# A change to a kernel

A Trainium2 kernel in Tile for eight cores. Each change is traced through the code before it is run; then its result is given, and at the end why.

## The inputs

From the reference program:

~~~python
D_MODEL = 1024
BATCH = 1
SEQ = 512
DEPTH = 1
SSD_D_INNER = 1024
SSD_HEAD_DIM = 64
SSD_HEADS = SSD_D_INNER // SSD_HEAD_DIM
SSD_GROUPS = 2
SSD_STATE = 128
SSD_CONV = 4
SSD_CHUNK = 128
SSD_CONV_DIM = SSD_D_INNER + 2 * SSD_GROUPS * SSD_STATE
ATTN_HEAD_DIM = 128
ATTN_HEADS_PER_GROUP = 4
DILATED_GROUPS = ((128, 1), (512, 4), (2048, 16))
ATTN_HEADS = ATTN_HEADS_PER_GROUP * len(DILATED_GROUPS)
ATTN_WIDTH = ATTN_HEADS * ATTN_HEAD_DIM
ATTN_OUT_WIDTH = ATTN_HEADS_PER_GROUP * ATTN_HEAD_DIM
POOL_WINDOWS = (2, 4, 8, 16)
POOL_WIDTH = 1024
POOL_GROUP_WIDTH = POOL_WIDTH // len(POOL_WINDOWS)
N_BRANCHES = 3
D_FF = 4 * D_MODEL
EPS = 1e-6
IN_SIZES = (SSD_D_INNER, SSD_CONV_DIM, SSD_HEADS, ATTN_WIDTH, ATTN_WIDTH, ATTN_WIDTH, POOL_WIDTH, N_BRANCHES * D_MODEL)
IN_WIDTH = SSD_D_INNER + SSD_CONV_DIM + SSD_HEADS + 3 * ATTN_WIDTH + POOL_WIDTH + N_BRANCHES * D_MODEL
kernel_name = "hybrid_ssd_dilattn_pool_gated"
_drawn_inputs = setup_float32
def setup_float32(seed: int = 0) -> dict:
    key = jax.random.key(0)
    ks = jax.random.split(key, 24)
    n = jax.random.normal
    L, D = DEPTH, D_MODEL
    u01 = jax.random.uniform(ks[9], (L, SSD_HEADS))
    dt0 = jnp.exp(u01 * (math.log(0.1) - math.log(0.001)) + math.log(0.001))
    return {
        "x": n(ks[0], (BATCH, SEQ, D), jnp.float32),
        "c": n(ks[1], (BATCH, D), jnp.float32),
        "w_ada": n(ks[2], (L, D, 6 * D)) * D ** -0.5,
        "b_ada": n(ks[3], (L, 6 * D)) * 0.01,
        "norm1_w": 1.0 + 0.05 * n(ks[4], (L, D)),
        "norm2_w": 1.0 + 0.05 * n(ks[5], (L, D)),
        "w_in": n(ks[6], (L, D, IN_WIDTH)) * D ** -0.5,
        "conv_w": n(ks[7], (L, SSD_CONV, SSD_CONV_DIM)) * SSD_CONV ** -0.5,
        "conv_b": n(ks[8], (L, SSD_CONV_DIM)) * 0.01,
        "dt_bias": dt0 + jnp.log(-jnp.expm1(-dt0)),
        "a_log": jnp.log(jax.random.uniform(ks[10], (L, SSD_HEADS), minval=1.0, maxval=16.0)),
        "d_skip": 1.0 + 0.05 * n(ks[11], (L, SSD_HEADS)),
        "ssd_norm_w": 1.0 + 0.05 * n(ks[12], (L, SSD_D_INNER)),
        "w_ssd_out": n(ks[13], (L, SSD_D_INNER, D)) * SSD_D_INNER ** -0.5,
        "q_norm_w": 1.0 + 0.05 * n(ks[14], (L, ATTN_HEAD_DIM)),
        "k_norm_w": 1.0 + 0.05 * n(ks[15], (L, ATTN_HEAD_DIM)),
        "w_attn_out": n(ks[16], (L, ATTN_OUT_WIDTH, D)) * ATTN_OUT_WIDTH ** -0.5,
        "w_pool_mix": n(ks[17], (L, len(POOL_WINDOWS), POOL_GROUP_WIDTH, POOL_GROUP_WIDTH)) * POOL_GROUP_WIDTH ** -0.5,
        "pool_scale": 1.0 + 0.05 * n(ks[18], (L, POOL_WIDTH)),
        "w_pool_out": n(ks[19], (L, POOL_WIDTH, D)) * POOL_WIDTH ** -0.5,
        "w_out": n(ks[20], (L, D, D)) * D ** -0.5,
        "w_ff1": n(ks[21], (L, D, D_FF)) * D ** -0.5,
        "w_ff2": n(ks[22], (L, D_FF, D)) * D_FF ** -0.5,
    }
def setup_float32(seed=0):
    import zlib
    import numpy as np
    out = dict(_drawn_inputs(seed))
    spreads = {}
    factors = {'b_ada': 3.101,
     'conv_b': 8.0,
     'd_skip': 7.707,
     'ssd_norm_w': 3.972,
     'q_norm_w': 8.0,
     'k_norm_w': 8.0,
     'pool_scale': 3.813}
    for name, (base, spread) in spreads.items():
        noise = np.random.default_rng([zlib.crc32(name.encode()), seed]).standard_normal(out[name].shape)
        drawn = base * np.exp(spread * noise) if base else spread * noise
        out[name] = __import__('jax').numpy.asarray(drawn.astype(out[name].dtype))
    for name, factor in factors.items():
        out[name] = (out[name] * factor).astype(out[name].dtype)
    return out
def setup_inputs():
    return {k: jnp.asarray(v).astype(jnp.bfloat16) for k, v in setup_float32(0).items()}
~~~

## The kernel

This version passes the check below.

~~~python
import math
import ml_dtypes
import numpy as np
import concourse.bass as bass
from concourse import mybir
BF = mybir.dt.bfloat16
F32 = mybir.dt.float32
A = mybir.AluOpType
AF = mybir.ActivationFunctionType
AX = mybir.AxisListType
RG = [list(range(8))]
EPS = 1e-6
NEG = -1e30
DBG = None
def input_shard_spec():
    return {"w_pool_out": (None, None, ("core_a", "core_b", "hbm"))}
def _slopes(n):
    def pow2(k):
        start = 2.0 ** (-8.0 / k)
        return [start ** (i + 1) for i in range(k)]
    c = 2 ** math.floor(math.log2(n))
    s = pow2(n) if c == n else pow2(c) + pow2(2 * c)[0::2][: n - c]
    return np.sort(np.asarray(s, np.float32))[::-1].copy()
def _attn_dist():
    out = np.full((8, 128, 1280), NEG, np.float32)
    a = np.arange(128)[:, None]
    b = np.arange(128)[None, :]
    for r in range(8):
        p = r % 2
        for r2 in range(2):
            for q in range(2):
                for rho in range(2):
                    d = (4 * a + 2 * r2 + p) - (4 * b + 2 * rho + q)
                    c0 = r2 * 512 + (q * 2 + rho) * 128
                    out[r, :, c0:c0 + 128] = np.where((d >= 0) & (d <= 128), -d, NEG)
        d = 4 * (a - b)
        out[r, :, 1024:1152] = np.where(d >= 0, -d, NEG)
        out[r, :, 1152:1280] = np.where((d >= 0) & ((a - b) % 4 == 0), -d, NEG)
    return out.astype(ml_dtypes.bfloat16)
def _pool_band():
    out = np.zeros((8, 128, 272), np.float32)
    s = np.arange(128)[:, None]
    t = np.arange(128)[None, :]
    for r in range(8):
        w = 2 ** (r // 2 + 1)
        inw = (s <= t) & (s > t - w)
        cnt = np.minimum(t + 1, w)
        out[r, :, 0:128] = inw / cnt - (s == t)
        out[r, :, 128:256] = inw / w - (s == t)
        t16 = np.arange(16)[None, :]
        out[r, :, 256:272] = ((s - 128) > t16 - w) / w
    return out.astype(ml_dtypes.bfloat16)
def kernel(tc, ins, outs):
    nc = tc.nc
    PE, DVE, ACT, POOL, SP = nc.tensor, nc.vector, nc.scalar, nc.gpsimd, nc.sync
    def dbg(name, ap):
        if DBG is not None and name in DBG:
            d = nc.dram_tensor(name, list(ap.shape), ap.dtype)
            SP.dma_start(d[:], ap)
    ident_np = np.eye(128, dtype=np.float32)
    sidx = np.arange(128)
    tri_np = (sidx[:, None] <= sidx[None, :]).astype(np.float32)
    cf = nc.inline_tensor(np.ascontiguousarray(np.concatenate([tri_np, ident_np], 1)), name="cf32")
    cb = nc.inline_tensor(np.ascontiguousarray(np.concatenate(
        [ident_np, np.where(tri_np > 0, 0.0, NEG)], 1).astype(ml_dtypes.bfloat16)), name="cbf16")
    sel_np = np.zeros((24, 12, 128), np.float32)
    for j in range(8):
        sel_np[[j, j + 8, j + 16], j] = 1.0
    for j in range(4):
        sel_np[[j, j + 4], 8 + j] = 1.0
    csel = nc.inline_tensor(np.ascontiguousarray(sel_np.reshape(24, -1).astype(ml_dtypes.bfloat16)), name="csel")
    cdist = nc.inline_tensor(_attn_dist(), name="cdist")
    cslope = nc.inline_tensor(np.ascontiguousarray(_slopes(12).reshape(3, 4).T[np.arange(8) // 2]), name="cslope")
    cband = nc.inline_tensor(_pool_band(), name="cband")
    pid = nc.partition_id()
    g = pid // 4
    hi = pid // 2
    par = pid % 2
    bcs = hi % 2
    def dep(a, b, sync=True):
        cls = mybir.DependencyClass.Sync if sync else mybir.DependencyClass.NoSync
        tc.add_manual_dep(a.ins, b.ins.name, mybir.DependencyInfo(cls, mybir.DependencyReason.DATA), reason="order")
    with tc.sbuf_pool(name="sb", bufs=1) as sb, \
            tc.psum_pool(name="ps", bufs=6) as ps, tc.psum_pool(name="ps2", bufs=1) as ps2, \
            nc.allow_non_contiguous_dma(reason="small"), nc.allow_low_precision(reason="bf16"), \
            tc.manual_schedule(engines={mybir.EngineType.PE, mybir.EngineType.DVE, mybir.EngineType.Activation}):
        def pst(dtype=F32, n=512):
            return ps.tile([128, n], dtype, name="pst", tag="pst")
        c_sb = sb.tile([128, 8], BF, name="c_sb")
        SP.dma_start(c_sb[:], ins["c"][0].rearrange("(p k) -> p k", p=128))
        rowsA = sb.tile([56, 128], BF, name="rowsA")
        cb_sb = sb.tile([128, 256], BF, name="cb_sb")
        ACT.dma_start(cb_sb[:], cb[:])
        identb = cb_sb[:, 0:128]
        maskneg = cb_sb[:, 128:256]
        x_sb = sb.tile([128, 4, 1024], BF, name="x_sb", tag="t_x")
        xv = ins["x"][0].rearrange("(t p) d -> p t d", p=128)
        SP.dma_start(x_sb[:, 0], xv[:, 0])
        ACT.dma_start(x_sb[:, 1], xv[:, 1])
        ACT.dma_start(x_sb[:, 2], xv[:, 2])
        w_adaA = sb.tile([128, 8, 256], BF, name="w_adaA", tag="t_adaA")
        SP.dma_start(w_adaA[:], ins["w_ada"][0].rearrange("(p k) n -> p k n", p=128)[:, :, bass.ds(pid * 256, 256)])
        SP.dma_start(x_sb[:, 3], xv[:, 3])
        SP.dma_start(rowsA[0:48, :], ins["b_ada"][0].rearrange("(a b) -> a b", b=128))
        SP.dma_start(rowsA[48:56, :], ins["norm1_w"][0].rearrange("(a b) -> a b", b=128))
        wv = ins["w_in"][0].rearrange("(k p) n -> p k n", p=128)
        w4 = sb.tile([128, 4 * 1024 + 64], BF, name="w4", tag="t_w4")
        def w4s(slot):
            return w4[:, slot * 1024:(slot + 1) * 1024].rearrange("p (k n) -> p k n", k=8)
        w_dt = sb.tile([128, 8, 2], BF, name="w_dt")
        SP.dma_start(w_dt[:], wv[:, :, bass.ds(pid * 2 + 2560, 2)])
        w_bc = w4s(0)
        SP.dma_start(w_bc, wv[:, :, bass.ds(g * 128 + bcs * 256 + 2048, 128)])
        dtp_sb = sb.tile([128, 2, 2], BF, name="dtp_sb")
        SP.dma_start(dtp_sb[:, 0, :], ins["dt_bias"][0, bass.ds(pid * 2, 2)].partition_broadcast(128))
        SP.dma_start(dtp_sb[:, 1, :], ins["a_log"][0, bass.ds(pid * 2, 2)].partition_broadcast(128))
        cf_sb = sb.tile([128, 256], F32, name="cf_sb")
        SP.dma_start(cf_sb[:], cf[:])
        tri = cf_sb[:, 0:128]
        identf = cf_sb[:, 128:256]
        rowsB = sb.tile([78, 128], BF, name="rowsB")
        POOL.dma_start(rowsB[0:48, :], ins["conv_w"][0].rearrange("k (a b) -> (k a) b", b=128))
        POOL.dma_start(rowsB[48:60, :], ins["conv_b"][0].rearrange("(a b) -> a b", b=128))
        POOL.dma_start(rowsB[60:68, :], ins["norm2_w"][0].rearrange("(a b) -> a b", b=128))
        POOL.dma_start(rowsB[68:76, :], ins["ssd_norm_w"][0].rearrange("(a b) -> a b", b=128))
        POOL.dma_start(rowsB[76:77, :], ins["q_norm_w"][:, :])
        POOL.dma_start(rowsB[77:78, :], ins["k_norm_w"][:, :])
        rowsP = sb.tile([4, 256], BF, name="rowsP")
        POOL.dma_start(rowsP[:], ins["pool_scale"][0].rearrange("(a b) -> a b", b=256))
        dsk = sb.tile([128, 1], BF, name="dsk")
        for h in range(2):
            POOL.dma_start(dsk[h * 64:(h + 1) * 64, :], ins["d_skip"][0, bass.ds(pid * 2 + h, 1)].partition_broadcast(64))
        sel = sb.tile([24, 12, 128], BF, name="sel")
        SP.dma_start(sel[:], csel[:].rearrange("p (j m) -> p j m", j=12))
        dist = sb.tile([128, 1280], BF, name="dist", tag="t_mix")
        slope = sb.tile([128, 3], F32, name="slope")
        SP.dma_start(slope[:], cslope[bass.ds(pid, 1), :].squeeze(0).partition_broadcast(128))
        SP.dma_start(dist[:], cdist[bass.ds(pid, 1)].squeeze(0))
        ACT.preload_act_table_set("natural_log_exp_and_others")
        eps_sb = sb.tile([128, 1], F32, name="eps_sb")
        DVE.memset(eps_sb[:], EPS)
        nhalf = sb.tile([128, 12], F32, name="nhalf")
        DVE.memset(nhalf[:], -0.5)
        phalf = sb.tile([128, 4], F32, name="phalf")
        DVE.memset(phalf[:], 0.5)
        onesb = sb.tile([128, 1], BF, name="onesb")
        DVE.memset(onesb[:], 1.0)
        onesf = sb.tile([128, 128], F32, name="onesf")
        DVE.memset(onesf[:], 1.0)
        xw = sb.tile([128, 515], BF, name="xw")
        DVE.memset(xw[:, 0:3], 0.0)
        bcw = sb.tile([128, 2, 515], BF, name="bcw")
        DVE.memset(bcw[:, :, 0:3], 0.0)
        def gather(out, in_, pat, stream):
            with tc.collective(replica_groups=RG, shared_outs=[out], sems=1, stream=stream) as cc:
                (recv,) = cc.sems
                kw = {"rearrange": pat} if "R p S" in pat.split("->")[0] else {"repeat": pat}
                cc.remote_dma_broadcast_einops(out, in_, remote_sem=recv, **kw)
                cc.wait_inc(recv, 16, acquire=[out])
        GP = "R p f -> S p R f"
        wz = sb.tile([128, 512], BF, name="wz", tag="th", bufs=3)
        DVE.memset(wz[:], 0.0)
        wu_ps = pst()
        for _ in range(13):
            PE.matmul(wu_ps[:], lhsT=wz[:, 0:128], rhs=wz[:], start=True, stop=True)
        ce = sb.tile([128, 8], F32, name="ce")
        ACT.activation(ce[:], c_sb[:], AF.Exp, scale=-1.0)
        ss = sb.tile([128, 5], F32, name="ss")
        rs1 = sb.tile([128, 4], F32, name="rs1")
        xn = sb.tile([128, 4, 1024], BF, name="xn", tag="t_xn")
        colsA_ps = pst(BF, 1024)
        tps = [pst(BF, 1024) for _ in range(4)]
        jts = [sb.tile([128, 1024], BF, name=f"junk{t}", tag="junk", bufs=2) for t in range(2)]
        def rstd(c0, c1):
            ACT.activation(rs1[:, c0:c1], ss[:, c0:c1], AF.Ln, scale=1.0 / 1024, bias=eps_sb[:])
            ACT.activation(rs1[:, c0:c1], rs1[:, c0:c1], AF.Exp, scale=-0.5)
        DVE.scalar_tensor_tensor(jts[1][:], x_sb[:, 1], 1.0, x_sb[:, 1], op0=A.mult, op1=A.mult, accum_out=ss[:, 1:2])
        DVE.tensor_scalar(ce[:], ce[:], 1.0, None, op0=A.add)
        cr = sb.tile([128, 8], F32, name="cr")
        DVE.reciprocal(cr[:], ce[:])
        cond = sb.tile([128, 8], BF, name="cond")
        DVE.tensor_tensor(cond[:], c_sb[:], cr[:], op=A.mult)
        ACT.activation(jts[0][:], x_sb[:, 0], AF.Square, accum_out=ss[:, 0:1])
        rstd(0, 1)
        ACT.activation(jts[0][:], x_sb[:, 2], AF.Square, accum_out=ss[:, 2:3])
        rstd(1, 3)
        ACT.activation(jts[0][:, 0:512], x_sb[:, 3, 0:512], AF.Square, accum_out=ss[:, 3:4])
        colsA = sb.tile([128, 56], F32, name="colsA")
        mod_ps = pst()
        modA = sb.tile([128, 2], F32, name="modA")
        def xnorm(t, c0=0, c1=1024):
            DVE.tensor_scalar(xn[:, t, c0:c1], x_sb[:, t, c0:c1], rs1[:, t:t + 1], None, op0=A.mult)
        def xtr(t, ks):
            for k in ks:
                PE.transpose(tps[k // 2][:, (k % 2) * 512 + t * 128:(k % 2) * 512 + (t + 1) * 128],
                             xn[:, t, k * 128:(k + 1) * 128], identb)
        xnorm(0)
        xtr(0, range(8))
        PE.transpose(colsA_ps[:, 0:56], rowsA[:], identb[0:56, 0:56])
        for t in range(2):
            for k in range(8):
                PE.matmul(mod_ps[:, t:t + 1], lhsT=w_adaA[:, k, t * 128:(t + 1) * 128], rhs=cond[:, k:k + 1],
                          start=k == 0, stop=k == 7)
        xnorm(1)
        DVE.tensor_copy(colsA[:], colsA_ps[:, 0:56])
        modA_i = DVE.tensor_tensor(modA[:], mod_ps[:, 0:2], colsA[:, bass.ds(pid * 2, 2)], op=A.add)
        mods = sb.tile([128, 8, 2], F32, name="mods")
        gather(mods[:], modA[:], GP, "m")
        xtr(1, range(8))
        DVE.scalar_tensor_tensor(jts[1][:, 0:512], x_sb[:, 3, 512:1024], 1.0, x_sb[:, 3, 512:1024], op0=A.mult, op1=A.mult,
                                 accum_out=ss[:, 4:5])
        xnorm(2)
        xtr(2, range(8))
        DVE.tensor_tensor(ss[:, 3:4], ss[:, 3:4], ss[:, 4:5], op=A.add)
        rstd(3, 4)
        xnorm(3, 0, 512)
        xnorm(3, 512, 1024)
        xtr(3, range(8))
        nA = sb.tile([128, 2], F32, name="nA")
        ACT.activation(nA[:], dtp_sb[:, 1, :], AF.Exp)
        lds = []
        def ld(t, src, w=3):
            i_ = SP.dma_start(t, src)
            dep(i_, modA_i if len(lds) < w else lds[len(lds) - w])
            lds.append(i_)
        def wload(name, off, slot=None):
            if slot is None:
                t = sb.tile([128, 8, 128], BF, name=name)[:]
            else:
                t = w4s(slot)
            ld(t, wv[:, :, bass.ds(off, 128)])
            return t
        w_xs = wload("w_xs", pid * 128 + 1024, 1)
        w_qkv = sb.tile([128, 8, 9, 128], BF, name="w_qkv", tag="t_qkv")
        for j in range(9):
            ld(w_qkv[:, :, j, :], wv[:, :, bass.ds(hi * 128 + (2576 + 512 * j), 128)])
        w_z = wload("w_z", pid * 128, 2)
        w_u = wload("w_u", pid * 128 + 7184, 3)
        band = sb.tile([128, 272], BF, name="band")
        ld(band[:], cband[bass.ds(pid, 1)].squeeze(0))
        w_g = [wload(f"w_g{m}", pid * 128 + (8208 + 1024 * m)) for m in range(3)]
        w_adaB = sb.tile([128, 8, 512], BF, name="w_adaB", tag="t_adaB")
        ld(w_adaB[:], ins["w_ada"][0].rearrange("(p k) n -> p k n", p=128)[:, :, bass.ds(pid * 512 + 2048, 512)])
        w_mix = sb.tile([128, 8, 256], BF, name="w_mix", tag="t_mix")
        ld(w_mix[:], ins["w_pool_mix"][0].rearrange("g (ih p) o -> p (g ih) o", p=128))
        def oload(name, key, nk):
            t = sb.tile([128, nk, 128], BF, name=name)
            ld(t[:], ins[key][0].rearrange("(k p) n -> p k n", p=128)[:, :, bass.ds(pid * 128, 128)])
            return t
        w_po = sb.tile([128, 4, 2, 128], BF, name="w_po")
        ld(w_po[:], ins["w_pool_out"][0].rearrange("(g p o) n -> p g o n", p=128, o=2))
        w_so = oload("w_so", "w_ssd_out", 8)
        w_ao = oload("w_ao", "w_attn_out", 4)
        w_o = oload("w_o", "w_out", 8)
        w_f1 = sb.tile([128, 8, 512], BF, name="w_f1")
        f1v = ins["w_ff1"][0].rearrange("(k p) n -> p k n", p=128)
        for kk in range(2):
            ld(w_f1[:, kk * 4:kk * 4 + 4], f1v[:, kk * 4:kk * 4 + 4, bass.ds(pid * 512, 512)])
        w_f2 = sb.tile([128, 4, 1024], BF, name="w_f2")
        for jj in range(2):
            ld(w_f2[:, jj * 2:jj * 2 + 2], ins["w_ff2"][0, bass.ds(pid * 512 + jj * 256, 256), :].rearrange("(j p) n -> p j n", p=128))
        hT = sb.tile([128, 8, 512], BF, name="hT", tag="t_hT")
        al1 = sb.tile([128, 8], F32, name="al1")
        mflat = mods[:].rearrange("p r t -> p (r t)")
        DVE.scalar_tensor_tensor(al1[:], mflat[:, 8:16], 1.0, colsA[:, 48:56], op0=A.add, op1=A.mult)
        for k in range(8):
            src = tps[k // 2][:, (k % 2) * 512:(k % 2) * 512 + 512]
            if k not in (2, 4, 6):
                DVE.tensor_scalar(hT[:, k], src, al1[:, k:k + 1], mflat[:, k:k + 1], op0=A.mult, op1=A.add)
            else:
                ACT.activation(hT[:, k], src, AF.Identity, scale=al1[:, k:k + 1], bias=mflat[:, k:k + 1])
        dbg("d_hT", hT[:])
        abias = sb.tile([128, 2, 768], F32, name="abias", tag="t_ab")
        for m in (1, 2):
            for r2 in range(2):
                POOL.tensor_scalar(abias[:, r2, 384 + m * 128:512 + m * 128], dist[:, 896 + m * 128:1024 + m * 128], slope[:, m:m + 1], None,
                                   op0=A.mult)
        POOL.tensor_scalar(abias[:, 0, 0:512], dist[:, 0:512], slope[:, 0:1], None, op0=A.mult)
        cols_ps = pst(BF, 1024)
        PE.transpose(cols_ps[:, 0:78], rowsB[:], identb[0:78, 0:78])
        for o in range(2):
            PE.transpose(cols_ps[:, 78 + 4 * o:82 + 4 * o], rowsP[:, o:256:2], identb[0:4, 0:4])
        payb = sb.tile([128, 256], BF, name="payb")
        bc_ps = pst()
        for k in range(8):
            PE.matmul(bc_ps[:, 0:256], lhsT=w_bc[:, k],
                      rhs=hT[:, k, bass.ds(par, 256, step=2)].rearrange("p (a r) -> p r a", r=2), start=k == 0, stop=k == 7)
        ACT.copy(payb[:], bc_ps[:, 0:256])
        colsB = sb.tile([128, 86], F32, name="colsB")
        ACT.copy(colsB[:], cols_ps[:, 0:86])
        evb = sb.tile([128, 8, 256], BF, name="evb")
        gather(evb[:], payb[:], GP, "b")
        POOL.tensor_scalar(abias[:, 1, 0:512], dist[:, 512:1024], slope[:, 0:1], None, op0=A.mult)
        dt_ps = pst()
        for k in range(8):
            for t in range(4):
                PE.matmul(dt_ps[:, t * 2:t * 2 + 2], lhsT=hT[:, k, t * 128:(t + 1) * 128], rhs=w_dt[:, k, :],
                          start=k == 0 and t == 0, stop=k == 7, skip_group_check=True)
        cols = sb.tile([128, 17], F32, name="cols")
        DVE.tensor_copy(cols[:, 0:4], colsB[:, bass.ds(pid, 4, step=12)])
        DVE.tensor_copy(cols[:, 12:13], colsB[:, bass.ds(pid + 48, 1)])
        DVE.tensor_copy(cols[:, 13:15], colsB[:, bass.ds(g + 56, 2, step=2)])
        hcb = sb.tile([128, 3], F32, name="hcb")
        DVE.tensor_scalar(hcb[:], cols[:, 12:15], 0.5, None, op0=A.mult)
        cdiag = sb.tile([128, 12, 128], BF, name="cdiag")
        for j in range(4):
            DVE.tensor_scalar(cdiag[:, j], identb, cols[:, j:j + 1], None, op0=A.mult)
        dtr = sb.tile([128, 4, 2], F32, name="dtr")
        DVE.tensor_tensor(dtr[:], dt_ps[:, 0:8].rearrange("p (t h) -> p t h", h=2),
                          dtp_sb[:, 0:1, :].broadcast_to([128, 4, 2]), op=A.add)
        dta = sb.tile([128, 4, 2], F32, name="dta")
        DVE.tensor_scalar(dta[:], dtr[:], 0.0, -1.0, op0=A.max, op1=A.mult)
        DVE.scalar_tensor_tensor(dta[:], dta[:], 2.0, dtr[:], op0=A.mult, op1=A.add)
        ACT.activation(dta[:], dta[:], AF.Exp)
        ACT.activation(dta[:], dta[:], AF.Ln, bias=1.0)
        ACT.preload_act_table_set("exp_and_others")
        dt = sb.tile([128, 4, 2], F32, name="dt")
        DVE.scalar_tensor_tensor(dt[:], dtr[:], 0.0, dta[:], op0=A.max, op1=A.add)
        dtA = sb.tile([128, 2, 4], F32, name="dtA")
        DVE.scalar_tensor_tensor(dtA[:].rearrange("p h t -> p t h"), dt[:], -1.0, nA[:].unsqueeze(1).broadcast_to([128, 4, 2]),
                                 op0=A.mult, op1=A.mult)
        xoT = sb.tile([128, 512], BF, name="xoT")
        xo_ps = pst(BF, 1024)
        for t in range(4):
            PE.transpose(xo_ps[:, t * 128:(t + 1) * 128], x_sb[:, t, bass.ds(pid * 128, 128)], identb)
        ACT.copy(xoT[:], xo_ps[:, 0:512])
        def projT(w):
            p_ = pst()
            for k in range(8):
                PE.matmul(p_[:], lhsT=w[:, k], rhs=hT[:, k], start=k == 0, stop=k == 7)
            return p_
        def conv(win, j0):
            cp = pst()
            for k in range(4):
                PE.matmul(cp[:], lhsT=cdiag[:, j0 + k], rhs=win[:, k:k + 512], start=k == 0, stop=k == 3)
            return cp
        def silu1(cp, ci):
            th = sb.tile([128, 512], BF, name=f"th{ci}", tag="th", bufs=3)
            ACT.activation(th[:], cp[:], AF.Tanh, scale=0.5, bias=hcb[:, ci:ci + 1])
            return th
        def silu2(cp, th, out, ci):
            DVE.tensor_scalar(th[:], th[:], 0.5, 0.5, op0=A.mult, op1=A.add)
            DVE.scalar_tensor_tensor(out, cp[:], cols[:, 12 + ci:13 + ci], th[:], op0=A.add, op1=A.mult)
        xsT = sb.tile([128, 512], BF, name="xsT")
        BT = sb.tile([128, 512], BF, name="BT")
        CT = sb.tile([128, 512], BF, name="CT")
        DVE.tensor_copy(cols[:, 4:8], colsB[:, bass.ds(g + 8, 4, step=12)])
        DVE.tensor_copy(cols[:, 8:12], colsB[:, bass.ds(g + 10, 4, step=12)])
        DVE.tensor_copy(cols[:, 15:17], colsB[:, bass.ds(pid + 60, 2, step=8)])
        for j in range(4, 12):
            DVE.tensor_scalar(cdiag[:, j], identb, cols[:, j:j + 1], None, op0=A.mult)
        p_ = projT(w_xs)
        ACT.copy(xw[:, 3:515], p_[:])
        ac_ps = pst()
        PE.matmul(ac_ps[:, 0:8], lhsT=tri, rhs=dtA[:].rearrange("p h t -> p (h t)"), start=True, stop=True)
        cpx = conv(xw, 0)
        acum = sb.tile([128, 8], F32, name="acum")
        DVE.tensor_copy(acum[:], ac_ps[:, 0:8])
        ac3 = sb.tile([128, 24], BF, name="ac3")
        acr = sb.tile([128, 8], F32, name="acr")
        DVE.tensor_copy(ac3[:, 0:8], acum[:])
        DVE.tensor_tensor(acr[:], acum[:], ac3[:, 0:8], op=A.subtract)
        DVE.tensor_copy(ac3[:, 8:16], acr[:])
        DVE.tensor_tensor(ac3[:, 16:24], acr[:], ac3[:, 8:16], op=A.subtract)
        act_ps = pst(BF, 1024)
        thx = silu1(cpx, 0)
        wqk = sb.tile([128, 1], F32, name="wqk")
        DVE.scalar_tensor_tensor(wqk[:], colsB[:, 76:77], 128 ** -0.5, colsB[:, 77:78], op0=A.mult, op1=A.mult)
        dskf = sb.tile([128, 1], F32, name="dskf")
        DVE.tensor_copy(dskf[:], dsk[:])
        silu2(cpx, thx, xsT[:], 0)
        dbg("d_xsT", xsT[:])
        payk = sb.tile([128, 512], BF, name="payk")
        qT = sb.tile([128, 2, 3, 128], BF, name="qT")
        kT = sb.tile([128, 2, 2, 128], BF, name="kT")
        v_sb = sb.tile([128, 2, 2, 128], BF, name="v_sb")
        def proj3(j, r2):
            pj = pst()
            for k in range(8):
                PE.matmul(pj[:, 0:384], lhsT=hT[:, k, bass.ds(par + 2 * r2, 128, step=4)],
                          rhs=w_qkv[:, k, j * 3:j * 3 + 3].rearrange("p a b -> p (a b)"), start=k == 0, stop=k == 7)
            return pj
        sqt = [sb.tile([128, 6, 128], F32, name=f"sq{j}", tag="sqsc", bufs=2) for j in range(2)]
        s6 = [sb.tile([128, 6], F32, name=f"s6{j}") for j in range(2)]
        r6 = [sb.tile([128, 6], F32, name=f"r6{j}") for j in range(2)]
        qkn = [sb.tile([128, 6, 128], BF, name=f"qkn{j}", tag="qp", bufs=2) for j in range(2)]
        pq = {}
        def qk_sq(j, r2):
            ACT.activation(sqt[j][:, r2 * 3:r2 * 3 + 3].rearrange("p a b -> p (a b)"), pq[j, r2][:, 0:384], AF.Square)
        def qk_red(j, r2):
            DVE.tensor_reduce(s6[j][:, r2 * 3:r2 * 3 + 3], sqt[j][:, r2 * 3:r2 * 3 + 3], axis=AX.X, op=A.add)
        def qk_pow(j):
            DVE.tensor_scalar(s6[j][:], s6[j][:], 1.0 / 128, EPS, op0=A.mult, op1=A.add)
            POOL.tensor_tensor(r6[j][:], s6[j][:], nhalf[:, 0:6], op=A.pow)
        def qk_nrm(j):
            for r2 in range(2):
                DVE.tensor_tensor(qkn[j][:, r2 * 3:r2 * 3 + 3], pq[j, r2][:, 0:384].rearrange("p (a b) -> p a b", a=3),
                                  r6[j][:, r2 * 3:r2 * 3 + 3].unsqueeze(2).broadcast_to([128, 3, 128]), op=A.mult)
        def qk_tr(j):
            tp = pst(BF, 1024)
            for m in range(6):
                PE.transpose(tp[:, m * 128:(m + 1) * 128], qkn[j][:, m], identb)
            return tp
        PE.transpose(act_ps[0:24, 0:128], ac3[:], identb)
        acT = sb.tile([24, 2, 128], BF, name="acT")
        DVE.tensor_copy(acT[:, 0], act_ps[0:24, 0:128])
        DVE.tensor_scalar(acT[:, 1], act_ps[0:24, 0:128], -1.0, None, op0=A.mult)
        pq[0, 0] = proj3(0, 0)
        ab_ps = ps2.tile([128, 2, 4, 128], F32, name="ab_ps", tag="big")
        eac = sb.tile([128, 2, 4, 128], BF, name="eac")
        for h in range(2):
            for t in range(4):
                PE.matmul(ab_ps[:, h, t], lhsT=sel[:, h * 4 + t], rhs=acT[:, 0], start=t == 0, stop=False, skip_group_check=True)
        qk_sq(0, 0)
        for m in range(2):
            for q in range(2):
                DVE.tensor_copy(
                    bcw[:, m, 3:515].rearrange("p (a r q) -> p q r a", r=2, q=2)[:, q],
                    evb[:, bass.ds(g * 4 + (2 * m + q), 1), :].squeeze(1).rearrange("p (r a) -> p r a", r=2))
        ACT.activation(eac[:].rearrange("p h t l -> p (h t l)"), ab_ps[:].rearrange("p h t l -> p (h t l)"), AF.Exp)
        pq[0, 1] = proj3(0, 1)
        qk_red(0, 0)
        cd = sb.tile([128, 8], F32, name="cd")
        DVE.tensor_copy(cd[:].rearrange("p (h t) -> p h t", h=2), ab_ps[:, :, :, 127])
        wd = sb.tile([128, 8], F32, name="wd")
        DVE.tensor_tensor(wd[:], cd[:], acum[:], op=A.subtract)
        qk_sq(0, 1)
        cpB = conv(bcw[:, 0], 4)
        qk_red(0, 1)
        qk_pow(0)
        thB = silu1(cpB, 1)
        cpC = conv(bcw[:, 1], 8)
        silu2(cpB, thB, BT[:], 1)
        thC = silu1(cpC, 2)
        ACT.activation(wd[:], wd[:], AF.Exp)
        ACT.activation(cd[:], cd[:], AF.Exp)
        for h in range(2):
            PE.matmul(ab_ps[:, h], lhsT=acT[:, 1], rhs=sel[:, h * 4:h * 4 + 4], start=False, stop=False, skip_group_check=True)
            PE.matmul(ab_ps[:, h], lhsT=identb, rhs=maskneg.unsqueeze(1).broadcast_to([128, 4, 128]), start=False, stop=True,
                      skip_group_check=True)
        dec = sb.tile([128, 2, 4, 128], BF, name="dec")
        qk_nrm(0)
        silu2(cpC, thC, CT[:], 2)
        dbg("d_BT", BT[:])
        dbg("d_CT", CT[:])
        ACT.activation(dec[:].rearrange("p h t l -> p (h t l)"), ab_ps[:].rearrange("p h t l -> p (h t l)"), AF.Exp)
        pq[1, 0] = proj3(1, 0)
        qk_sq(1, 0)
        tpq = qk_tr(0)
        pq[1, 1] = proj3(1, 1)
        DVE.tensor_scalar(qT[:].rearrange("p r m a -> p (r m a)"), tpq[:, 0:768], wqk[:], None, op0=A.mult)
        qk_red(1, 0)
        tx = pst(BF, 1024)
        for t in range(4):
            PE.transpose(tx[:, t * 128:(t + 1) * 128], xsT[:, t * 128:(t + 1) * 128], identb)
        for t in range(3):
            PE.transpose(tx[:, 512 + t * 128:512 + (t + 1) * 128], BT[:, t * 128:(t + 1) * 128], identb)
        cbt_ps = pst()
        for t in range(4):
            PE.matmul(cbt_ps[:, t * 128:(t + 1) * 128], lhsT=BT[:, t * 128:(t + 1) * 128], rhs=CT[:, t * 128:(t + 1) * 128],
                      start=True, stop=True)
        qk_sq(1, 1)
        Brow = sb.tile([128, 3, 128], BF, name="Brow")
        ACT.copy(Brow[:].rearrange("p a b -> p (a b)"), tx[:, 512:896])
        cbt = sb.tile([128, 512], BF, name="cbt", tag="th", bufs=3)
        ACT.copy(cbt[:], cbt_ps[:])
        qk_red(1, 1)
        qk_pow(1)
        X = sb.tile([128, 4, 2, 64], BF, name="X")
        DVE.tensor_tensor(X[:], tx[:, 0:512].rearrange("p (t h e) -> p t h e", t=4, h=2),
                          dt[:].unsqueeze(3).broadcast_to([128, 4, 2, 64]), op=A.mult)
        Xd = sb.tile([128, 3, 2, 64], BF, name="Xd")
        DVE.tensor_tensor(Xd[:], X[:, 0:3], wd[:].rearrange("p (h t) -> p t h", h=2)[:, 0:3].unsqueeze(3).broadcast_to([128, 3, 2, 64]),
                          op=A.mult)
        qk_nrm(1)
        pv0 = proj3(2, 0)
        pv1 = proj3(2, 1)
        tpk = qk_tr(1)
        t3 = tpk[:, 0:768].rearrange("p (r m a) -> p r m a", r=2, m=3)
        evkv = sb.tile([128, 2, 8, 256], BF, name="evkv", tag="t_xn")
        ACT.copy(payk[:, 256:384], pv0[:, 0:128])
        ACT.copy(payk[:, 0:256].rearrange("p (r a) -> p r a", r=2), t3[:, :, 0])
        gather(evkv[:, 0], payk[:, 0:256], GP, "k")
        ACT.copy(v_sb[:, 0].rearrange("p a b -> p (a b)"), pv0[:, 128:384])
        ACT.copy(kT[:], t3[:, :, 1:3])
        ACT.copy(payk[:, 384:512], pv1[:, 0:128])
        gather(evkv[:, 1], payk[:, 256:512], GP, "v")
        ACT.copy(v_sb[:, 1].rearrange("p a b -> p (a b)"), pv1[:, 128:384])
        for h in range(2):
            DVE.tensor_tensor(dec[:, h].rearrange("p t l -> p (t l)"), cbt[:], dec[:, h].rearrange("p t l -> p (t l)"), op=A.mult)
        Ch = sb.tile([128, 2, 3, 128], BF, name="Ch")
        for h in range(2):
            DVE.tensor_tensor(Ch[:, h].rearrange("p t l -> p (t l)"), CT[:, 128:512], eac[:, h, 1:4].rearrange("p t l -> p (t l)"), op=A.mult)
        st_ps = pst()
        for t in range(3):
            PE.matmul(st_ps[:, t * 128:(t + 1) * 128], lhsT=Brow[:, t], rhs=Xd[:, t].rearrange("p h e -> p (h e)"),
                      start=True, stop=True)
        H = sb.tile([128, 3, 128], F32, name="H")
        Hb = sb.tile([128, 3, 128], BF, name="Hb")
        ACT.copy(H[:, 0], st_ps[:, 0:128])
        for t in (1, 2):
            for h in range(2):
                DVE.scalar_tensor_tensor(H[:, t, h * 64:(h + 1) * 64], H[:, t - 1, h * 64:(h + 1) * 64], cd[:, h * 4 + t:h * 4 + t + 1],
                                         st_ps[:, t * 128 + h * 64:t * 128 + (h + 1) * 64], op0=A.mult, op1=A.add)
        ACT.copy(Hb[:], H[:])
        zs = sb.tile([128, 512], BF, name="zs")
        pz = projT(w_z)
        thz = sb.tile([128, 512], BF, name="thz", tag="th", bufs=3)
        ACT.activation(thz[:], pz[:], AF.Tanh, scale=0.5)
        DVE.scalar_tensor_tensor(zs[:], thz[:], 1.0, pz[:], op0=A.add, op1=A.mult)
        y_ps = pst()
        for t in range(4):
            for h in range(2):
                PE.matmul(y_ps[h * 64:(h + 1) * 64, t * 128:(t + 1) * 128], lhsT=X[:, t, h], rhs=dec[:, h, t],
                          start=t == 0, stop=t == 0, skip_group_check=True)
        for t in range(1, 4):
            for h in range(2):
                PE.matmul(y_ps[h * 64:(h + 1) * 64, t * 128:(t + 1) * 128], lhsT=Hb[:, t - 1, h * 64:(h + 1) * 64],
                          rhs=Ch[:, h, t - 1], start=False, stop=True, skip_group_check=True)
        yb = sb.tile([128, 512], BF, name="yb")
        yf = sb.tile([128, 512], F32, name="yf")
        DVE.scalar_tensor_tensor(yf[:], xsT[:], dskf[:], y_ps[:], op0=A.mult, op1=A.add)
        DVE.tensor_tensor(yb[:], yf[:], zs[:], op=A.mult)
        dbg("d_yb", yb[:])
        ysq = sb.tile([128, 512], BF, name="ysq", tag="th", bufs=3)
        ACT.activation(ysq[:], yb[:], AF.Square)
        oT = sb.tile([128, 256], BF, name="oT")
        mx = [sb.tile([128, 1], F32, name=f"mx{r2}") for r2 in range(2)]
        nmx = [sb.tile([128, 1], F32, name=f"nmx{r2}") for r2 in range(2)]
        sm = [sb.tile([128, 1], F32, name=f"sm{r2}") for r2 in range(2)]
        rv = [sb.tile([128, 1], F32, name=f"rv{r2}") for r2 in range(2)]
        scs = [sb.tile([128, 768], F32, name=f"sc{r2}", tag="sqsc", bufs=2) for r2 in range(2)]
        prs = [sb.tile([128, 768], BF, name=f"pr{r2}", tag="qp", bufs=2) for r2 in range(2)]
        pTs = [sb.tile([128, 6, 128], BF, name=f"pT{r2}", tag="pT", bufs=2) for r2 in range(2)]
        def att_scores(r2):
            sc_ps = ps2.tile([128, 1024], F32, name="sc_ps", tag="big")
            for gi in range(2):
                PE.matmul(sc_ps[:, 512 + gi * 128:512 + (gi + 1) * 128], lhsT=qT[:, r2, 1 + gi], rhs=kT[:, r2, gi], start=True, stop=True)
            for q in range(2):
                PE.matmul(sc_ps[:, q * 256:(q + 1) * 256], lhsT=qT[:, r2, 0], rhs=evkv[:, 0, bass.ds(hi * 2 + q, 1), :].squeeze(1),
                          start=True, stop=True)
            DVE.tensor_tensor_reduce(scs[r2][:], sc_ps[:, 0:768], abias[:, r2], 1.0, NEG, A.add, A.max, mx[r2][:])
            DVE.tensor_scalar(nmx[r2][:], mx[r2][:], -1.0, None, op0=A.mult)
            ACT.activation(prs[r2][:], scs[r2][:], AF.Exp, bias=nmx[r2][:], accum_out=sm[r2][:])
        def att_nrm(r2):
            DVE.reciprocal(rv[r2][:], sm[r2][:])
            DVE.tensor_scalar(prs[r2][:], prs[r2][:], rv[r2][:], None, op0=A.mult)
        def att_tr(r2):
            tp = pst(BF, 1024)
            for b in range(6):
                PE.transpose(tp[:, b * 128:(b + 1) * 128], prs[r2][:, b * 128:(b + 1) * 128], identb)
            ACT.copy(pTs[r2][:].rearrange("p a b -> p (a b)"), tp[:, 0:768])
        def att_pv(r2):
            o_ps = pst()
            for b in range(6):
                if b < 4:
                    vv = evkv[:, 1, bass.ds(hi * 2 + b // 2, 1), (b % 2) * 128:(b % 2) * 128 + 128].squeeze(1)
                else:
                    vv = v_sb[:, r2, b - 4]
                PE.matmul(o_ps[:, 0:128], lhsT=vv, rhs=pTs[r2][:, b], start=b == 0, stop=b == 5)
            DVE.tensor_copy(oT[:, r2 * 128:(r2 + 1) * 128], o_ps[:, 0:128])
        gt = {}
        for m in range(3):
            gt[m] = sb.tile([128, 512], BF, name=f"gate{m}")
        def gate(m, hs):
            sl = slice(hs * 256, hs * 256 + 256)
            p_ = pst()
            for k in range(8):
                PE.matmul(p_[:, 0:256], lhsT=w_g[m][:, k], rhs=hT[:, k, sl], start=k == 0, stop=k == 7)
            ACT.activation(gt[m][:, sl], p_[:, 0:256], AF.Tanh, scale=0.5)
        def gate_fin(m, hs):
            sl = slice(hs * 256, hs * 256 + 256)
            DVE.tensor_scalar(gt[m][:, sl], gt[m][:, sl], 0.5, 0.5, op0=A.mult, op1=A.add)
        modB_ps = pst()
        for m in range(4):
            for k in range(8):
                PE.matmul(modB_ps[:, m:m + 1], lhsT=w_adaB[:, k, m * 128:(m + 1) * 128], rhs=cond[:, k:k + 1], start=k == 0, stop=k == 7)
        modB = sb.tile([128, 4], F32, name="modB")
        DVE.tensor_tensor(modB[:], modB_ps[:, 0:4], colsA[:, bass.ds(pid * 4 + 16, 4)], op=A.add)
        modg = sb.tile([128, 8, 4], F32, name="modg")
        gather(modg[:], modB[:], GP, "n")
        att_scores(0)
        u_ps = pst()
        for t in range(4):
            for k in range(8):
                PE.matmul(u_ps[:, t * 128:(t + 1) * 128], lhsT=hT[:, k, t * 128:(t + 1) * 128], rhs=w_u[:, k],
                          start=k == 0, stop=k == 7)
        u_sb = sb.tile([128, 4, 128], BF, name="u_sb")
        ACT.copy(u_sb[:].rearrange("p a b -> p (a b)"), u_ps[:])
        ss_ps = pst()
        for t in range(4):
            PE.matmul(ss_ps[:, t:t + 1], lhsT=ysq[:, t * 128:(t + 1) * 128], rhs=onesb[:], start=True, stop=True)
        ssy = sb.tile([128, 4], F32, name="ssy")
        DVE.tensor_copy(ssy[:], ss_ps[:, 0:4])
        ssg = sb.tile([128, 8, 4], F32, name="ssg")
        gather(ssg[:], ssy[:], GP, "s")
        pl_ps = pst()
        for t in range(4):
            bm = band[:, 0:128] if t == 0 else band[:, 128:256]
            PE.matmul(pl_ps[:, t * 128:(t + 1) * 128], lhsT=u_sb[:, t], rhs=bm, start=t == 0, stop=t == 0, skip_group_check=True)
        for t in range(1, 4):
            PE.matmul(pl_ps[:, t * 128:t * 128 + 16], lhsT=u_sb[:, t - 1], rhs=band[:, 256:272], start=False, stop=True,
                      skip_group_check=True)
        plT = sb.tile([128, 512], BF, name="plT")
        ACT.copy(plT[:], pl_ps[:])
        dbg("d_plT", plT[:])
        pg = sb.tile([128, 8, 512], BF, name="pg", tag="t_x")
        gather(pg[:], plT[:], GP, "p")
        att_scores(1)
        att_nrm(0)
        gate(2, 0)
        sst = sb.tile([128, 4], F32, name="sst")
        DVE.tensor_reduce(sst[:], ssg[:, bass.ds(g * 4, 4), :].rearrange("p r t -> p t r"), axis=AX.X, op=A.add)
        DVE.tensor_scalar(sst[:], sst[:], 1.0 / 512, 4.0 * EPS, op0=A.mult, op1=A.add)
        rsy = sb.tile([128, 4], F32, name="rsy")
        POOL.tensor_tensor(rsy[:], sst[:], nhalf[:, 0:4], op=A.pow)
        att_tr(0)
        att_nrm(1)
        gate_fin(2, 0)
        gate(0, 0)
        rh = sb.tile([128, 8], BF, name="rh")
        DVE.tensor_copy(rh[:, 0:4], rsy[:])
        DVE.tensor_tensor(rh[:, 4:8], rsy[:], rh[:, 0:4], op=A.subtract)
        att_tr(1)
        att_pv(0)
        rt_ps = pst(BF, 1024)
        PE.transpose(rt_ps[0:8, 0:128], rh[:], identb)
        rt = sb.tile([8, 128], BF, name="rt")
        DVE.tensor_copy(rt[:], rt_ps[0:8, 0:128])
        att_pv(1)
        og = sb.tile([128, 8, 256], BF, name="og", tag="t_og")
        gather(og[:], oT[:], GP, "o")
        dbg("d_oT", oT[:])
        rb_ps = pst()
        for t in range(4):
            PE.matmul(rb_ps[:, t * 128:(t + 1) * 128], lhsT=sel[0:8, 8 + t], rhs=rt[:], start=True, stop=True)
        yn = sb.tile([128, 512], BF, name="yn")
        DVE.scalar_tensor_tensor(yn[:], yb[:], cols[:, 16:17], rb_ps[:], op0=A.mult, op1=A.mult)
        dbg("d_yn", yn[:])
        yg = sb.tile([128, 8, 512], BF, name="yg")
        gather(yg[:], yn[:], GP, "y")
        gate_fin(0, 0)
        gate(1, 0)
        gate_fin(1, 0)
        mgf = modg[:].rearrange("p r b -> p (r b)")
        own = sb.tile([128, 4], F32, name="own")
        DVE.tensor_copy(own[:], mgf[:, bass.ds(pid, 4, step=8)])
        g1c, sh2c, sc2c, g2c = (own[:, m:m + 1] for m in range(4))
        a2c = sb.tile([128, 1], F32, name="a2c")
        DVE.scalar_tensor_tensor(a2c[:], sc2c, 1.0, cols[:, 15:16], op0=A.add, op1=A.mult)
        sh2b = sb.tile([128, 8], BF, name="sh2b")
        DVE.tensor_copy(sh2b[:], mgf[:, 8:16])
        mixT = sb.tile([128, 8, 256], BF, name="mixT", tag="t_adaA")
        for gg in range(4):
            tp = pst(BF, 1024)
            for oh in range(2):
                for ih in range(2):
                    PE.transpose(tp[:, oh * 256 + ih * 128:oh * 256 + (ih + 1) * 128],
                                 w_mix[:, gg * 2 + ih, oh:256:2], identb)
            for oh in range(2):
                sc_ = colsB[:, 78 + oh * 4 + gg:79 + oh * 4 + gg]
                if oh == 0:
                    DVE.tensor_scalar(mixT[:, gg * 2 + oh], tp[:, oh * 256:(oh + 1) * 256], sc_, None, op0=A.mult)
                else:
                    ACT.activation(mixT[:, gg * 2 + oh], tp[:, oh * 256:(oh + 1) * 256], AF.Copy, scale=sc_)
        wpf = sb.tile([128, 8, 128], BF, name="wpf")
        for half in range(2):
            wp_ps = pst()
            for gi in range(4):
                gih = half * 4 + gi
                gg, ih = gih // 2, gih % 2
                for oh in range(2):
                    PE.matmul(wp_ps[:, gi * 128:(gi + 1) * 128], lhsT=mixT[:, gg * 2 + oh, ih * 128:(ih + 1) * 128],
                              rhs=w_po[:, gg, oh], start=oh == 0, stop=oh == 1)
            ACT.copy(wpf[:, half * 4:half * 4 + 4].rearrange("p a b -> p (a b)"), wp_ps[:])
        xb = sb.tile([128, 2, 512], F32, name="xb", tag="t_ab")
        x1, x1r = xb[:, 0], xb[:, 1]
        mg = sb.tile([128, 2, 256], BF, name="mg")
        mgg = sb.tile([128, 2, 8, 256], BF, name="mgg")
        m1 = [sb.tile([128, 256], F32, name=f"m1{hs}", tag="m1", bufs=2) for hs in range(2)]
        def pool_out(hs):
            sl = slice(hs * 256, hs * 256 + 256)
            pP = pst()
            for k in range(8):
                PE.matmul(pP[:, 0:256], lhsT=wpf[:, k], rhs=pg[:, k, sl], start=k == 0, stop=k == 7)
            DVE.tensor_tensor(m1[hs][:], pP[:, 0:256], gt[2][:, sl], op=A.mult)
        def attn_out(hs):
            sl = slice(hs * 256, hs * 256 + 256)
            pA = pst()
            for p2 in range(2):
                for i4 in range(4):
                    PE.matmul(pA[:, p2 * 128:(p2 + 1) * 128], lhsT=w_ao[:, i4],
                              rhs=og[:, 2 * i4 + p2].rearrange("e (r a) -> e r a", r=2)[:, :, hs * 64:hs * 64 + 64],
                              start=i4 == 0, stop=i4 == 3)
            m2 = sb.tile([128, 256], F32, name=f"m2{hs}", tag="m2", bufs=2)
            DVE.tensor_tensor(m2[:].rearrange("c (a r p) -> c a r p", r=2, p=2),
                              pA[:, 0:256].rearrange("c (p r a) -> c a r p", p=2, r=2),
                              gt[1][:, sl].rearrange("c (a r p) -> c a r p", r=2, p=2), op=A.mult)
            DVE.tensor_tensor(m1[hs][:], m1[hs][:], m2[:], op=A.add)
        def ssd_out(hs):
            sl = slice(hs * 256, hs * 256 + 256)
            pS = pst()
            for k in range(8):
                PE.matmul(pS[:, 0:256], lhsT=w_so[:, k], rhs=yg[:, k, sl], start=k == 0, stop=k == 7)
            m3 = sb.tile([128, 256], F32, name=f"m3{hs}", tag="m2", bufs=2)
            DVE.tensor_tensor(m3[:], pS[:, 0:256], gt[0][:, sl], op=A.mult)
            DVE.tensor_tensor(mg[:, hs, 0:256], m1[hs][:], m3[:], op=A.add)
            gather(mgg[:, hs], mg[:, hs], GP, f"g{hs}")
        pool_out(0)
        attn_out(0)
        ssd_out(0)
        for m in (2, 1, 0):
            gate(m, 1)
        for m in (2, 1, 0):
            gate_fin(m, 1)
        pool_out(1)
        attn_out(1)
        ssd_out(1)
        g2l = sb.tile([128, 128], F32, name="g2l")
        DVE.tensor_scalar(g2l[:], onesf[:], g2c, None, op0=A.mult)
        g2_ps = pst()
        PE.matmul(g2_ps[:, 0:128], lhsT=g2l[:], rhs=identf, start=True, stop=True)
        g2b = sb.tile([128, 128], F32, name="g2b")
        DVE.tensor_copy(g2b[:], g2_ps[:, 0:128])
        zgt = sb.tile([128, 2, 8, 256], BF, name="zgt", tag="t_w4")
        sqg = [sb.tile([128, 8, 2], F32, name=f"sqg{hs}") for hs in range(2)]
        sqp = [sb.tile([128, 2], F32, name=f"sqp{hs}") for hs in range(2)]
        zp = [sb.tile([128, 256], BF, name=f"zp{hs}") for hs in range(2)]
        x1q = [sb.tile([128, 256], BF, name=f"x1q{hs}") for hs in range(2)]
        def wout(hs):
            sl = slice(hs * 256, hs * 256 + 256)
            pO = pst()
            for k in range(8):
                PE.matmul(pO[:, 0:256], lhsT=w_o[:, k], rhs=mgg[:, hs, k, 0:256], start=k == 0, stop=k == 7)
            DVE.scalar_tensor_tensor(x1[:, sl], pO[:, 0:256], g1c, xoT[:, sl], op0=A.mult, op1=A.add)
            DVE.tensor_scalar(zp[hs][:], x1[:, sl], a2c[:], None, op0=A.mult)
            gather(zgt[:, hs], zp[hs][:], GP, f"z{hs}")
            ACT.activation(x1q[hs][:], x1[:, sl], AF.Square)
        def zsend(hs):
            s2_ps = pst()
            for t2 in range(2):
                PE.matmul(s2_ps[:, t2:t2 + 1], lhsT=x1q[hs][:, t2 * 128:(t2 + 1) * 128], rhs=onesb[:], start=True, stop=True)
            DVE.tensor_copy(sqp[hs][:], s2_ps[:, 0:2])
            gather(sqg[hs][:], sqp[hs][:], GP, f"q{hs}")
        wout(0)
        b_ps = pst()
        for j in range(4):
            for k in range(8):
                PE.matmul(b_ps[:, j:j + 1], lhsT=w_f1[:, k, j * 128:(j + 1) * 128], rhs=sh2b[:, k:k + 1], start=k == 0, stop=k == 7)
        bcol = sb.tile([128, 4], F32, name="bcol")
        zsend(0)
        DVE.tensor_copy(bcol[:], b_ps[:, 0:4])
        wout(1)
        zsend(1)
        def x1rows():
            xr_ps = pst()
            for t in range(4):
                PE.transpose(xr_ps[:, t * 128:(t + 1) * 128], x1[:, t * 128:(t + 1) * 128], identf)
            ACT.copy(x1r, xr_ps[:])
        ff = sb.tile([128, 2, 4, 256], BF, name="ff", tag="t_mix")
        pt = sb.tile([128, 4, 8, 128], BF, name="pt", tag="t_hT")
        late = sb.tile([128, 9216], BF, name="late", tag="t_qkv")
        prx = late[:, 0:4096].rearrange("p (t r f) -> p t r f", t=4, r=8)
        fin = late[:, 4096:8192].rearrange("p (t r c) -> p t r c", t=4, r=8)
        xo = sb.tile([128, 4, 128], BF, name="xo")
        r2s = []
        pf = {}
        sgbs = {}
        def up(hs, j):
            p_ = pst()
            for k in range(8):
                PE.matmul(p_[:, 0:256], lhsT=w_f1[:, k, j * 128:(j + 1) * 128], rhs=zgt[:, hs, k, 0:256], start=k == 0, stop=k == 7)
            pf[hs, j] = p_
        def sigma1(hs):
            s2 = sb.tile([128, 2], F32, name=f"s2{hs}")
            DVE.tensor_reduce(s2[:], sqg[hs][:].rearrange("p r t -> p t r"), axis=AX.X, op=A.add)
            DVE.tensor_scalar(s2[:], s2[:], 1.0 / 1024, EPS, op0=A.mult, op1=A.add)
            sig = sb.tile([128, 2], F32, name=f"sig{hs}")
            POOL.tensor_tensor(sig[:], s2[:], phalf[:, 0:2], op=A.pow)
            r2sq = sb.tile([128, 2], F32, name=f"r2sq{hs}")
            DVE.reciprocal(r2sq[:], s2[:])
            r2s.append(r2sq)
            sh = sb.tile([128, 8], BF, name=f"sh{hs}")
            DVE.memset(sh[:], 0.0)
            DVE.tensor_copy(sh[:, 0:2], sig[:])
            DVE.tensor_tensor(sh[:, 4:6], sig[:], sh[:, 0:2], op=A.subtract)
            sgbs[hs] = sh
        def sigma2(hs):
            st2_ps = pst(BF, 1024)
            PE.transpose(st2_ps[0:8, 0:128], sgbs[hs][:], identb)
            sT = sb.tile([8, 128], BF, name=f"sT{hs}")
            DVE.tensor_copy(sT[:], st2_ps[0:8, 0:128])
            return sT
        def sigma3(hs, sT):
            sb_ps = pst()
            for t in range(2):
                PE.matmul(sb_ps[:, t * 128:(t + 1) * 128], lhsT=sel[0:8, 8 + t], rhs=sT[:], start=True, stop=True)
            sgb = sb.tile([128, 256], F32, name=f"sgb{hs}", tag="m2", bufs=2)
            ACT.copy(sgb[:], sb_ps[:, 0:256])
            sgbs[hs] = sgb
        def act(hs, j):
            v = sb.tile([128, 256], F32, name=f"v{hs}{j}", tag="m1", bufs=2)
            DVE.scalar_tensor_tensor(v[:], sgbs[hs][:], bcol[:, j:j + 1], pf[hs, j][:, 0:256], op0=A.mult, op1=A.add)
            rl = sb.tile([128, 256], BF, name=f"rl{hs}{j}", tag="rl", bufs=3)
            ACT.activation(rl[:], v[:], AF.Relu)
            ACT.activation(ff[:, hs, j], rl[:], AF.Square)
        def ff2(t):
            hs, t2 = t // 2, t % 2
            for hf in range(2):
                pf = pst()
                for j in range(4):
                    PE.matmul(pf[:], lhsT=ff[:, hs, j, t2 * 128:(t2 + 1) * 128], rhs=w_f2[:, j, hf * 512:(hf + 1) * 512],
                              start=j == 0, stop=j == 3)
                dst = pt[:, t, hf * 4:hf * 4 + 4, :]
                src = pf[:].rearrange("p (s c) -> p s c", s=4)
                if hf == 0:
                    DVE.tensor_copy(dst, src)
                else:
                    ACT.copy(dst, src)
            gather(prx[:, t], pt[:, t], "R p S f -> S p R f", f"a{t}")
        def last(t):
            pR = pst()
            for k in range(8):
                PE.matmul(pR[:, 0:128], lhsT=identb, rhs=prx[:, t, k], start=k == 0, stop=k == 7)
            fo = sb.tile([128, 128], F32, name=f"fo{t}", tag="fo", bufs=2)
            DVE.scalar_tensor_tensor(fo[:], pR[:, 0:128], r2s[t // 2][:, t % 2:t % 2 + 1], g2b[:], op0=A.mult, op1=A.mult)
            DVE.tensor_tensor(xo[:, t], fo[:], x1r[:, t * 128:(t + 1) * 128], op=A.add)
            gather(fin[:, t], xo[:, t], "R p c -> S p R c", f"f{t}")
            (SP if t % 2 else ACT).dma_start(outs[0][0, t * 128:(t + 1) * 128, :], fin[:, t].rearrange("p r c -> p (r c)"))
        up(0, 0)
        sigma1(0)
        up(0, 1)
        st_a = sigma2(0)
        up(0, 2)
        sigma3(0, st_a)
        act(0, 0)
        act(0, 1)
        up(0, 3)
        act(0, 2)
        sigma1(1)
        up(1, 0)
        act(0, 3)
        st_b = sigma2(1)
        up(1, 1)
        sigma3(1, st_b)
        ff2(0)
        act(1, 0)
        act(1, 1)
        up(1, 2)
        ff2(1)
        act(1, 2)
        up(1, 3)
        x1rows()
        act(1, 3)
        ff2(2)
        last(0)
        ff2(3)
        last(1)
        last(2)
        last(3)
~~~

## The check

Each version is built for the chip and then run in the instruction-level simulator with its race detector on. The run must end, and the outputs must be finite and agree with the reference within bounds. A version can fail by a data race, a semaphore race, a deadlock, NaN or inf, wrong values, a read of memory that it has not written, or a refusal by the build. The simulator fills memory that was never written with NaN and refuses most reads of bytes that still belong to an earlier tile. Tile gives a tile its slot at its first write; tiles of one tag take their slots in the order in which the code first writes them, while other ready work may be reordered; a deadlock over slots is found when the kernel is built.

## Change 1, to the kernel above

~~~diff
--- before.py
+++ after.py
@@ -161,8 +161,10 @@
         wz = sb.tile([128, 512], BF, name="wz", tag="th", bufs=3)
         DVE.memset(wz[:], 0.0)
         wu_ps = pst()
-        for _ in range(13):
-            PE.matmul(wu_ps[:], lhsT=wz[:, 0:128], rhs=wz[:], start=True, stop=True)
+        def spin(n, w=512):
+            for _ in range(n):
+                PE.matmul(wu_ps[:, 0:w], lhsT=wz[:, 0:128], rhs=wz[:, 0:w], start=True, stop=True)
+        spin(13)
         ce = sb.tile([128, 8], F32, name="ce")
         ACT.activation(ce[:], c_sb[:], AF.Exp, scale=-1.0)
         ss = sb.tile([128, 5], F32, name="ss")
@@ -196,22 +198,23 @@
                              xn[:, t, k * 128:(k + 1) * 128], identb)
         xnorm(0)
         xtr(0, range(8))
-        PE.transpose(colsA_ps[:, 0:56], rowsA[:], identb[0:56, 0:56])
         for t in range(2):
             for k in range(8):
                 PE.matmul(mod_ps[:, t:t + 1], lhsT=w_adaA[:, k, t * 128:(t + 1) * 128], rhs=cond[:, k:k + 1],
                           start=k == 0, stop=k == 7)
         xnorm(1)
+        xtr(1, range(8))
+        PE.transpose(colsA_ps[:, 0:56], rowsA[:], identb[0:56, 0:56])
+        spin(2)
+        DVE.scalar_tensor_tensor(jts[1][:, 0:512], x_sb[:, 3, 512:1024], 1.0, x_sb[:, 3, 512:1024], op0=A.mult, op1=A.mult,
+                                 accum_out=ss[:, 4:5])
         DVE.tensor_copy(colsA[:], colsA_ps[:, 0:56])
         modA_i = DVE.tensor_tensor(modA[:], mod_ps[:, 0:2], colsA[:, bass.ds(pid * 2, 2)], op=A.add)
+        DVE.tensor_tensor(ss[:, 3:4], ss[:, 3:4], ss[:, 4:5], op=A.add)
         mods = sb.tile([128, 8, 2], F32, name="mods")
         gather(mods[:], modA[:], GP, "m")
-        xtr(1, range(8))
-        DVE.scalar_tensor_tensor(jts[1][:, 0:512], x_sb[:, 3, 512:1024], 1.0, x_sb[:, 3, 512:1024], op0=A.mult, op1=A.mult,
-                                 accum_out=ss[:, 4:5])
         xnorm(2)
         xtr(2, range(8))
-        DVE.tensor_tensor(ss[:, 3:4], ss[:, 3:4], ss[:, 4:5], op=A.add)
         rstd(3, 4)
         xnorm(3, 0, 512)
         xnorm(3, 512, 1024)
@@ -285,6 +288,8 @@
         for k in range(8):
             PE.matmul(bc_ps[:, 0:256], lhsT=w_bc[:, k],
                       rhs=hT[:, k, bass.ds(par, 256, step=2)].rearrange("p (a r) -> p r a", r=2), start=k == 0, stop=k == 7)
+            if k in (1, 3, 5):
+                spin(1, 256)
         ACT.copy(payb[:], bc_ps[:, 0:256])
         colsB = sb.tile([128, 86], F32, name="colsB")
         ACT.copy(colsB[:], cols_ps[:, 0:86])
~~~

### Trace

1. The diff, hunk by hunk.
 - Hunk 1: the 13 warm-up matmuls become `spin(n, w=512)`, which writes `wu_ps[:, 0:w]` (tag `pst`) and reads `wz` (tag `th`). `spin(13)` stands in the old place.
 - Hunk 2: the `colsA_ps` transpose moves behind the `mod_ps` matmuls and `xtr(1, ...)`. `spin(2)` follows it. The half-row square-sum for `ss[:, 4:5]` and the add into `ss[:, 3:4]` move earlier on DVE.
 - Hunk 3: `spin(1, 256)` runs inside the `bc_ps` loop after k = 1, 3 and 5.

2. Hunk 1 operands. With w=256, `wz[:, 0:256]` and `wu_ps[:, 0:256]` are 128x256, and the output is 256 fp32, inside one 2 KiB bank. `wz` is fully written by `DVE.memset(wz[:], 0.0)` before any spin. The operands are legal.

3. Hunk 2 on DVE. Does `ss[:, 3:4]` have its first half when the add reads it? `ACT.activation(jts[0][:, 0:512], x_sb[:, 3, 0:512], AF.Square, accum_out=ss[:, 3:4])` stands earlier in the code, and `ss[:, 4:5]` is written two DVE instructions before the add. `rstd(3, 4)` still comes after the add. `jts[1]` was last used by the square of tile 1, on the same engine. The values are the same as before.

4. `xn[:, 1]` for the moved `xtr(1, ...)`: `xnorm(1)` is still directly above it, and `rs1[:, 1:2]` comes from `rstd(1, 3)`. This closes by the written data.

5. `th` slots (bufs=3). `wz` now lives until the spin after k=5 of the `bc_ps` loop. The next `th` tiles are `th0`, `th1`, `th2`, first written after that loop, in `silu1`. Two other slots are free anyway, so nothing is held up.

6. `pst` slots. The pool is `tc.psum_pool(name="ps", bufs=6)`. Each `pst` tile is one 2 KiB bank: 512 x 4 bytes, or 1024 x 2 bytes in bf16. `ps2` holds `big`, [128, 1024] fp32, two banks. The total is 6 + 2 = 8, all the banks that the Trainium skill's PSUM page gives a partition.

7. First writes before the change: `wu_ps` (1), `tps[0..3]` in `xtr(0, range(8))` (2 to 5), `colsA_ps` (6), `mod_ps` (7). The seventh needs a release. `wu_ps` had its last access in the 13th warm-up matmul, so its bank went to `mod_ps`. The chain moved on.

8. First writes after the change: `wu_ps` (1), `tps[0..3]` (2 to 5), `mod_ps` (6) through its matmul at t=0, k=0, then `colsA_ps` (7) at `PE.transpose(colsA_ps[:, 0:56], ...)`. Which of the six banks can be released for it?
 - `wu_ps`: its later accessors are `spin(2)`, directly behind this transpose, and three spins in the `bc_ps` loop. PE is under `tc.manual_schedule`, so these stand behind the waiting transpose.
 - `mod_ps`: its reader is `modA_i = DVE.tensor_tensor(modA[:], mod_ps[:, 0:2], colsA[:, ...])`. `colsA` comes from `DVE.tensor_copy(colsA[:], colsA_ps[:, 0:56])`, which needs the waiting transpose.
 - `tps[0..3]`: their last writes are in `xtr(3, ...)`, behind the transpose on PE. Their readers write `hT` using `al1` and `mflat`, which need `mods`, gathered from `modA`, and so `colsA` again.

9. Could slots counted in the order of the `pst()` calls help? Then `wu_ps`, `colsA_ps` and the four `tps` fill the six, and `mod_ps` is seventh. `wu_ps` is still held by spins that follow the `mod_ps` matmuls on PE. `colsA_ps` is held until the DVE copy of a transpose now placed behind those matmuls. `tps` need `mods`, hence `mod_ps`. The cycle remains on that count too.

10. Hunk 3 by itself: the spin sits between accumulating matmuls of `bc_ps`, with `start=True` in another bank. The Trainium skill's PSUM page says the first matmul of a group clears written bits only in the bank it writes, so `bc_ps` sums would stand. Its cost is the longer life of `wu_ps`: with `cols_ps` and `bc_ps` also asking for banks, it stays held past the `hT` evacuation.

11. Weighing. The DVE reorder, the operands and the accumulation in `bc_ps` close. The seventh `pst` tile does not: all six holders wait, by PE order or by data, on the transpose that needs a bank. This is fixed by code order, so it is met on every schedule, before any value is computed. The forecast is a slot cycle found when the kernel is built.

Verdict before the run: it deadlocks (chance of passing: 3 in 100).

### Result

The version deadlocked.

~~~text
concourse.bass_interp.DeadlockException: Deadlock detected!
Tile pg_836 (needed by I-838, InstRemoteDMABroadcastHostgenTriggerAnt from kernel.py::155) is waiting for a slot of tag 't_x' of pool 'sb' (bufs=1); all of that tag's slots are held by x_sb_117.
Tile evkv_643 (needed by I-647, InstRemoteDMABroadcastHostgenTriggerAnt from kernel.py::155) is waiting for a slot of tag 't_xn' of pool 'sb' (bufs=1); all of that tag's slots are held by xn_188.
Tile pst_189 (needed by I-246, InstMatmult from kernel.py::207) is waiting for a slot of tag 'pst' (without tag= or offset=, a tile's tag is its name) of pool 'ps' (bufs=6); all of that tag's slots are held by pst_170, pst_190, pst_191, pst_192, pst_193, pst_210.
If the tiles on a line above must be live at the same time, raise bufs= for their tag or give some of them another tag.
Core 0, ins I-247, InstMatmult from kernel.py::166 deadlocked waiting for instruction I-246, InstMatmult from kernel.py::207 to start in instruction I-247
Core 0, ins I-248, InstMatmult from kernel.py::166 deadlocked waiting for instruction I-247, InstMatmult from kernel.py::166 to start in instruction I-248
Core 0, ins I-250, InstTensorCopy from kernel.py::211 deadlocked waiting for instruction I-246, InstMatmult from kernel.py::207 to complete in instruction I-250
Core 0, ins I-251, InstTensorTensor from kernel.py::212 deadlocked waiting for instruction I-250, InstTensorCopy from kernel.py::211 to complete in instruction I-251
Core 0, ins I-252, InstTensorTensor from kernel.py::213 deadlocked waiting for instruction I-251, InstTensorTensor from kernel.py::212 to start in instruction I-252
Core 0, ins I-257, InstRemoteDMABroadcastHostgenTriggerAnt from kernel.py::158 deadlocked waiting for instruction I-251, InstTensorTensor from kernel.py::212 to complete in instruction I-257
[cut]
~~~

## Trying a fix

Step 8 found it: I-246 (line 207) is the `colsA_ps` transpose, `pst_189`; the holders are `wu_ps` (`pst_170`), `tps` (`pst_190` to `pst_193`) and `mod_ps` (`pst_210`). I-247 is the spin behind it. A repair must keep `wu_ps` out of the six; tag `big` is idle then.

~~~diff
--- before.py
+++ after.py
@@ -161,5 +161,5 @@
         wz = sb.tile([128, 512], BF, name="wz", tag="th", bufs=3)
         DVE.memset(wz[:], 0.0)
-        wu_ps = pst()
+        wu_ps = ps2.tile([128, 512], F32, name="wu_ps", tag="big")
         def spin(n, w=512):
             for _ in range(n):
~~~

Four `tps`, `mod_ps` and `colsA_ps` now fill the six `pst` banks exactly, and `cols_ps` and `bc_ps` can follow once DVE has read the last two. The new risk is the single `big` slot: `ab_ps` must wait for the last spin, which stands earlier on PE, so no cycle forms. The slot stays two banks wide, keeping the total at 8. A second fault in the moved DVE lines seems unlikely. Chance of passing: 92 in 100.

The patched version passed the check.

The run confirms the cause and that no later stall or race lay behind it in the simulator; the patched version was not run on a chip. The patch cures the fault and keeps every line of the change. It ties `ab_ps` to the last spin, which precedes it on PE anyway. The "must" of the try is too strong: putting `colsA_ps` under `big` instead would also leave six tiles for the six banks, though no run tried it. No run tested a hunk alone.

## Why change 1 failed

The rule that decides is that a tile takes its slot at its first write, and here PE keeps its code order under `tc.manual_schedule`; the rule comes from the check's description. Before the change these lines were safe because `wu_ps` had its last access in the thirteenth warm-up matmul, so its bank could go to the seventh tile without waiting for anything behind it.

On a chip. The build stops while the instructions are being ordered, so no program exists and nothing reaches a chip.

The trace in hindsight. The forecast was right, by the right cause; step 8 decided it. Step 3 is false in a count: "`ss[:, 4:5]` is written two DVE instructions before the add". The copy into `colsA` and `modA_i` stand between, so the write is the third DVE instruction before the add; its conclusion on the values stands. Step 9 tried counting slots by `pst()` calls, a guess that the rule of first write excludes. The pass of the patched version bears out, for the simulator, what steps 3 and 10 concluded on the values after the DVE reorder and with spins inside the `bc_ps` accumulation.

To carry over. When a change adds later accesses to an old tile, or moves the first write or the last access of a tile, recount the live tiles of its tag in order of first write, and check that one holder can be released without the instruction that waits for the next slot.
